# A change to a kernel

A Trainium2 kernel in raw Bass. Each change is traced through the code before it is run; then its result is given, and at the end why.

## The inputs

From the reference program:

~~~python
D_MODEL = 1024
BATCH = 1
SEQ = 512
DEPTH = 1
PLE_DIM = 256
D_FF = 2816
N_HEADS = 8
N_KV_HEADS = 2
HEAD_DIM = 64
HEADS_PER_GROUP = N_HEADS // N_KV_HEADS
NSA_WIDTH = N_HEADS * HEAD_DIM
KV_WIDTH = N_KV_HEADS * HEAD_DIM
S5_WIDTH = D_MODEL - NSA_WIDTH
S5_GROUP = 16
S5_GROUPS = S5_WIDTH // S5_GROUP
S5_STATE = 64
CMP_LEN = 32
CMP_STRIDE = 16
CMP_HIDDEN = 256
SEL_BLOCK = 64
SEL_TOPK = 16
WINDOW = 512
Q_BLOCK = 128
ROPE_THETA = 10000.0
RMS_EPS = 1e-6
NEG = -1e30
BIG = 1e9
IN_COLS = NSA_WIDTH + 6 * KV_WIDTH + 3 * N_HEADS + S5_WIDTH
DEPTH_2 = 2
D_RG = D_MODEL
RG_HEADS = 8
RG_HEAD_DIM = D_RG // RG_HEADS
D_ML = D_MODEL
ML_HEADS = 4
ML_HEAD_DIM = D_ML // ML_HEADS
D_MIX = D_RG + D_ML
D_IN = 2 * D_RG + 3 * D_ML
CONV_WIDTH = 4
RG_C = 8.0
ML_CHUNK = 128
EPS = 1e-6
_drawn_inputs = setup_inputs
def setup_inputs(seed=0):
    out = dict(first_inputs(seed))
    for name, value in second_inputs(seed + 1).items():
        if name != "x":
            out[name + "_2"] = value
    return out
def setup_inputs(seed=0):
    import zlib
    import numpy as np
    out = dict(_drawn_inputs(seed))
    spreads = {}
    factors = {'norm_ffn1': 2.755,
     'norm_mix': 3.773,
     'cmp_pe_k': 8.0,
     'cmp_pe_v': 3.057,
     's5_a_re': 64.0,
     's5_a_im': 2.874,
     's5_log_dt': 2.899,
     's5_b_re': 4.05,
     's5_b_im': 4.067,
     's5_c_re': 4.102,
     's5_c_im': 4.021,
     's5_b_glu': 8.0,
     'norm_ffn2': 3.112,
     'norm_ple': 6.803,
     'norm_g_2': 8.0,
     'rg_conv_b_2': 5.302,
     'rg_w_a_2': 2.871,
     'rg_b_a_2': 23.766,
     'rg_b_x_2': 8.0,
     'ml_conv_b_2': 8.0,
     'ml_w_if_2': 8.0,
     'ml_norm_g_2': 8.0,
     'final_g_2': 8.15}
    for name, (base, spread) in spreads.items():
        noise = np.random.default_rng([zlib.crc32(name.encode()), seed]).standard_normal(out[name].shape)
        drawn = base * np.exp(spread * noise) if base else spread * noise
        out[name] = jnp.asarray(drawn.astype(out[name].dtype))
    for name, factor in factors.items():
        out[name] = (out[name] * factor).astype(out[name].dtype)
    return out
~~~

## The kernel

This version passes the check below. Parts that the changes do not touch are left out, as marked.

~~~python
from contextlib import ExitStack
import numpy as np
import concourse.bass as bass
from concourse import mybir
ALU = mybir.AluOpType
ACT = mybir.ActivationFunctionType
F32 = mybir.dt.float32
F32R = mybir.dt.float32r
AXX = mybir.AxisListType.X
P = 128
T = 512
KD = 8
NEG = -1e30
EPS = 1e-6
VEC_COLS = [
    ("norm_ffn1", 8), ("norm_mix", 8), ("norm_ffn2", 8), ("norm_ple", 8), ("norm_final", 8),
    ("a_re", 16), ("a_im", 16), ("log_dt", 16), ("s5_d", 4), ("b_glu", 4), ("pe_k", 16), ("pe_v", 16),
    ("norm_g", 16), ("b_ada", 48), ("rg_conv_w", 64), ("rg_conv_b", 16), ("rg_b_a", 16), ("rg_b_x", 16),
    ("rg_lam", 16), ("ml_conv_w", 64), ("ml_conv_b", 16), ("ml_norm_g", 16), ("final_g", 8), ("b_if", 2),
]
VEC_AT = {}
_n = 0
# ... lines 23 to 25 left out
NVEC = _n
CONST_COLS = [("cos", T), ("sin", T), ("ident", P), ("ones", P), ("rot", P), ("causal", P),
              ("cneg", 128), ("c01", 128), ("sel_i", P), ("sel_f", P)]
CONST_AT = {}
# ... lines 30 to 33 left out
NCONST = _n
def adas(half, i):
    if half == 0:
        return 2 if i >= 10 else 0
    return 2 if i < 11 else 1
def plan():
    out = []
    def ffn(z):
        for half in range(2):
            for mi in range(11):
                out.extend(("w13" + z, (half * 11 + mi) * 2 + x, 1024, True) for x in range(2))
            out.extend(("w2" + z, half * 8 + m, 1408, True) for m in range(8))
    ffn("a")
    out.extend(("w_inA", c, 1024, True) for c in range(12))
    out.extend((f"w_inV{z}", None, 1024 + 192 * z, True) for z in range(2))
    out.extend((n, c, 1024, False) for n in ("wk1", "wv1") for c in range(4))
    out.extend(("w_glu", m, 512, False) for m in range(4))
    out.extend(("w_out", m, 1024, False) for m in range(8))
    ffn("b")
    out.extend(("w_pg", m, 1024, True) for m in range(8))
    for l in range(2):
        for part in (0, 2, 1):
            out.extend(("w_in2", 40 * l + 8 * part + m, 1024, True) for m in range(8))
        out.extend(("ml_wqk", 4 * l + c, 1024, False) for c in range(4))
        out.extend(("ml_wv", 2 * l + c, 1024, False) for c in range(2))
        out.extend(("ml_wvT", 2 * l + c, 1024, False) for c in range(2))
        for h in range(4):
            out.extend(("w_in2", 40 * l + 8 * part + 2 * h + j, 1024, True) for part in (3, 4) for j in range(2))
        out.extend(("w_out2", 16 * l + c, 1024, True) for c in range(16))
    return out
class Queue:
    def __init__(self, sem):
        self.sem, self.n, self.ops, self.seen = sem, 0, [], {}
    def wait(self, *tokens):
        for t in tokens:
            if t is None:
                continue
            if isinstance(t, list):
                self.wait(*t)
                continue
            sem, value = t
            if self.seen.get(id(sem), 0) < value:
                self.seen[id(sem)] = value
                self.ops.append(lambda e, s=sem, v=value: e.wait_ge(s, v))
    def __call__(self, fn, *tokens, sig=True):
        self.wait(*tokens)
        if sig:
            self.n += 1
            self.ops.append(lambda e: fn(e).then_inc(self.sem, 1))
            return (self.sem, self.n)
        self.ops.append(fn)
        return None
    @property
    def last(self):
        return (self.sem, self.n)
def program(nc, D, out):
    ctx = ExitStack()
    with ctx:
        def sem(name):
            return ctx.enter_context(nc.semaphore(name))
        at = [0]
        base = (nc.sbuf_base + 31) // 32 * 32
        def place(name, offset, n, dt=F32):
            return nc.alloc_sbuf_tensor_at(name, [P, n], dt, offset=base + 4 * offset)
        def sb(name, n, dt=F32):
            at[0] += (n + 7) // 8 * 8
            return place(name, at[0] - (n + 7) // 8 * 8, n, dt)
        def tiles_(t):
            return t[:, :].rearrange("p (k t) -> p k t", t=T)
        H = tiles_(sb("H", KD * T))
        at_hn = at[0]
        HNH, HNL = tiles_(sb("HNH", KD * T, F32R)), tiles_(sb("HNL", KD * T, F32R))
        HX = place("HX", at_hn, 2 * KD * T)
        TMPf = sb("TMP", 4 * T)
        TMP = tiles_(TMPf)
        SQf = sb("SQ", 2 * T)
        SQ = tiles_(SQf)
        ACC = sb("ACC", T)[:, :]
        RSf = sb("RS", 2 * T)
        RS, RR = RSf[:, 0:T], RSf[:, T:2 * T]
        CONST = sb("CONST", NCONST)
        VEC = sb("VEC", NVEC)
        MOD = sb("MOD", 48)
        GS = sb("GS", 40)
        LA = sb("LA", 6 * 16)
        NAR = 20800
        at_ar = at[0]
        AR = sb("AR", NAR)
        NSLOT, SLOT = 3, 1408
        RAW = sb("RAW", NSLOT * SLOT)
        NW = 3
        WHI, WLO = sb("WHI", NW * SLOT, F32R), sb("WLO", NW * SLOT, F32R)
        assert base + 4 * at[0] <= 229344, at[0]
        HIDH, HIDL = tiles_(place("HIDH", at_ar + 7168, 11 * T, F32R)), tiles_(place("HIDL", at_ar + 7168 + 11 * T, 11 * T, F32R))
        YRH, YRL = tiles_(place("YRH", at_ar + 8224, 8 * T, F32R)), tiles_(place("YRL", at_ar, 8 * T, F32R))
        PS = [ctx.enter_context(nc.psum_tensor(f"PS{b}", [P, T], F32)) for b in range(8)]
        def const(name):
            a, w = CONST_AT[name]
            return CONST[:, a:a + w]
        def vec(name, i=None, n=1):
            a, w = VEC_AT[name]
            return VEC[:, a:a + w] if i is None else VEC[:, a + i:a + i + n]
        COS, SIN, IDENT, ONES, ROT = (const(n) for n in ("cos", "sin", "ident", "ones", "rot"))
# ... lines 137 to 169 left out
        def ahead():
            k = asked[0]
            while len(got) < len(order) and len(got) < k + 3 and slot_free[len(got) % NSLOT] is not None:
                if order[len(got)][3] and w_free[nsplit[0] % NW] is None:
                    break
                fetch()
        def ask(name, i, split):
            k = asked[0]
            assert order[k][0] == name and order[k][1] == i and order[k][3] == split, (k, order[k], name, i)
            while len(got) <= k:
                fetch()
            asked[0] += 1
            ahead()
            return got[k]
        def shaped(v, shape):
            if len(shape) == 2:
                return v.rearrange("p (a b) -> p a b", b=shape[1])
            return v
        def chunk(name, i, shape):
            raw, s, tok = ask(name, i, False)
            return shaped(raw, shape), s, tok
        def release(s, *tokens):
            slot_free[s] = list(tokens)
            ahead()
        def wchunk(name, i, k, m=P):
            hi, lo, w, th, tl = ask(name, i, True)
            return shaped(hi, (k, m)), shaped(lo, (k, m)), w, th, tl
        def wrelease(w, *tokens):
            w_free[w] = list(tokens)
            ahead()
        own = [0]
        def load(dst, src, q=sp, *tokens):
            s = sem(f"s_ld{own[0]}")
            own[0] += 1
            q.wait(*tokens)
            q.ops.append(lambda e: e.dma_start(dst, src).then_inc(s, 16))
            return (s, 16)
        banks = [(b, []) for b in range(7)]
        STAT = PS[7]
        def take():
            b, tokens = banks.pop(0)
            pe.wait(*tokens)
            return b
        def give(b, *tokens):
            banks.append((b, list(tokens)))
        def mm(o, l, r, start=True, stop=True, *tokens, sig=False):
            return pe(lambda e: e.matmul(o, l, r, start=start, stop=stop, skip_group_check=True), *tokens, sig=sig)
        def tr(o, i, ident, *tokens, sig=False):
            return pe(lambda e: e.transpose(o, i, ident), *tokens, sig=sig)
        def dense(o, lhs, rhs, wtok, xtoks):
            n = len(lhs)
            t = None
            for k in range(n):
                t = mm(o, lhs[k], rhs[k], k == 0, k == n - 1, wtok if k == 0 else None, xtoks[k], sig=k == n - 1)
            return t
        def dense3(o, w, xh, xl, xt, off=0, n=None, start=True, stop=True):
            hi, lo, _, th, tl = w
            n = n or len(xh)
            for k in range(n):
                mm(o, hi[:, k, :], xh[off + k], start and k == 0, False, th, xt[off + k][0])
                mm(o, lo[:, k, :], xh[off + k], False, False, tl)
            for k in range(n):
                t = mm(o, hi[:, k, :], xl[off + k], False, stop and k == n - 1, xt[off + k][1], sig=k == n - 1)
            return t
        def A(q, o, i, f, *tokens, **kw):
            return q(lambda e: e.activation(o, i, f, **kw), *tokens)
        def TT(q, o, a, b, op, *tokens):
            return q(lambda e: e.tensor_tensor(o, a, b, op), *tokens)
        def TS(q, o, a, s1, s2, op0, op1, *tokens):
            if op1 is None:
                return q(lambda e: e.tensor_scalar(o, a, s1, None, op0), *tokens)
            return q(lambda e: e.tensor_scalar(o, a, s1, s2, op0, op1), *tokens)
        def STT(o, a, s, b, op0, op1, *tokens):
            return dve(lambda e: e.scalar_tensor_tensor(out=o, in0=a, scalar=s, in1=b, op0=op0, op1=op1), *tokens)
        def RECIP(o, i, *tokens):
            return dve(lambda e: e.reciprocal(o, i), *tokens)
        def bc(ap, axis, shape):
            return ap.unsqueeze(axis).to_broadcast(shape)
        M_, A_, S_ = ALU.mult, ALU.add, ALU.subtract
        def everyone():
            return [pe.last, act.last, dve.last, pool.last]
        def ar(at, *shape):
            n = int(np.prod(shape))
            assert at + n <= NAR, (at, shape)
            v = AR[:, at:at + n]
            if len(shape) == 2:
                v = v.rearrange("p (a b) -> p a b", b=shape[1])
            if len(shape) == 3:
                v = v.rearrange("p (a b c) -> p a b c", b=shape[1], c=shape[2])
            return v
# ... lines 260 to 262 left out
        HT = [t_xs[k // 2] for k in range(KD)]
        HNHk, HNLk = [HNH[:, k, :] for k in range(KD)], [HNL[:, k, :] for k in range(KD)]
        sq_free = [None, None]
        acc_free = [None]
        first = {}
        def square(k, acc, tok, scale=1.0):
            if k == 0:
                first[id(acc)] = A(act, acc, H[:, k, :], ACT.Square, tok, acc_free[0], scale=scale)
                return first[id(acc)]
            t = A(act, SQ[:, k % 2, :], H[:, k, :], ACT.Square, tok, sq_free[k % 2], scale=scale)
            sq_free[k % 2] = TT(pool, acc, acc, SQ[:, k % 2, :], A_, t, first[id(acc)], pool.last)
            return sq_free[k % 2]
        stat_free = [None]
        def colsum(acc, tok):
            t = mm(STAT[:, :], ONES, acc, True, True, tok, t_const, stat_free[0], sig=True)
            return t
        def rstd(dst, src, n, *tokens):
            t = TS(dve, dst, src, 1.0 / n, EPS, M_, A_, *tokens)
            back = t
            t = A(act, dst, dst, ACT.Sqrt, t)
            return RECIP(dst, dst, t), back
        rs = {"tok": None, "acc": None}
        def split_x(k, gain, tok, *free):
            h = A(act, HNH[:, k, :], H[:, k, :], ACT.Copy, tok, t_vec, *free, scale=gain)
            l = STT(HNL[:, k, :], H[:, k, :], gain, HNH[:, k, :].bitcast(F32), M_, S_, h)
            return h, l
        def need_rs(*readers):
            if rs["acc"] is not None:
                t = colsum(ACC, rs["acc"])
                rs["acc"] = None
                rs["tok"], stat_free[0] = rstd(RS, STAT[:, :], 1024.0, t, *readers)
                acc_free[0] = t
            return rs["tok"]
        def next_norm(name, xt, free):
            def post(m):
                t = square(m, ACC, HT[m])
                xt[m] = split_x(m, vec(name, m), HT[m], free())
                if m == KD - 1:
                    rs["acc"] = t
            return post
        CB = ar(5120, 1024)
        ada_at = [0]
        ada_c = []
        def ada_start(t):
            t_c = load(CB, D["c"].partition_broadcast(P), act, t)
            t_cs = A(act, STMP[:, 0:1024], CB, ACT.Silu, t_c, t)
            ada_c.append(dve(lambda e: e.tensor_copy(CB, STMP[:, 0:1024]), t_cs))
            return ada_c[0]
        ada_sem = [sem(f"s_ada{i}") for i in range(2)]
        ada_free = [[], []]
        def ada():
            c = ada_at[0]
            ada_at[0] += 1
            w = STMP[:, 1024 * (c % 2):1024 * (c % 2) + 1024]
            pool.wait(ada_free[c % 2], ada_c)
            pool.ops.append(lambda e: e.dma_start(w, D["w_ada"][c]).then_inc(ada_sem[c % 2], 16))
            t = dve(lambda e: e.tensor_tensor_reduce(
                out=w, in0=w, in1=CB, scale=1.0, scalar=0.0, op0=M_, op1=A_,
                accum_out=MOD[:, c:c + 1]), (ada_sem[c % 2], 16 * (c // 2 + 1)), ada_c)
            ada_free[c % 2] = [t]
        tmp_free = [[], [], [], []]
        HIDHk, HIDLk = [HIDH[:, k, :] for k in range(11)], [HIDL[:, k, :] for k in range(11)]
        def ffn(w13, w2, xt, post, pre=None, side=lambda half, i: None):
            hid_free = pre
            for half in range(2):
                hidt = []
                for mi in range(11):
                    bs = []
                    for z in range(2):
                        w = wchunk(w13, (half * 11 + mi) * 2 + z, 8)
                        b = take()
                        t = dense3(PS[b][:, :], w, HNHk, HNLk, xt)
                        wrelease(w[2], t)
                        bs.append((b, t))
                    x13[0] = t
                    q = mi % 3
                    r = need_rs()
                    (bA, tA), (bB, tB) = bs
                    d = TT(dve, TMP[:, q, :], PS[bA][:, :], RS, M_, r, tA, tmp_free[q])
                    give(bA, d)
                    a = A(act, TMP[:, q, :], TMP[:, q, :], ACT.Silu, d)
                    d = TT(dve, TMP[:, q, :], TMP[:, q, :], PS[bB][:, :], M_, a, tB)
                    give(bB, d)
                    h = A(act, HIDH[:, mi, :], TMP[:, q, :], ACT.Copy, d, hid_free)
                    l = TT(dve, HIDL[:, mi, :], TMP[:, q, :], HIDH[:, mi, :].bitcast(F32), S_, h)
                    tmp_free[q] = [l]
                    hidt.append((h, l))
                    side(half, mi)
                for m in range(KD):
                    w = wchunk(w2, half * 8 + m, 11)
                    b = take()
                    t = dense3(PS[b][:, :], w, HIDHk, HIDLk, hidt)
                    wrelease(w[2], t)
                    d = TT(dve, TMP[:, 3, :], PS[b][:, :], RS, M_, t, tmp_free[3])
                    give(b, d)
                    HT[m] = STT(H[:, m, :], TMP[:, 3, :], 0.5, H[:, m, :], M_, A_, d, HT[m])
                    tmp_free[3] = [HT[m]]
                    if half:
                        post(m)
                    side(half, 11 + m)
                hid_free = t
            return t
        x13 = [None]
        TC, TSN = ar(0, 16, P), ar(2048, 16, P)
        SBr, SBi = ar(4096, 4, P), ar(4608, 4, P)
        CR, CI = ar(5120, 16, 32), ar(5632, 16, 32)
        CpR, CpI = ar(6144, 16, 32), ar(6656, 16, 32)
        U = ar(7168, 4, T)
        SMALL = AR[:, 20512:20512 + 256]
        RHO = AR[:, 20784:20800]
        t_sb = load(AR[:, 4096:6144], D["s5_bc"], act)
        def sm(i):
            return SMALL[:, 16 * i:16 * i + 16]
        STMP = ar(18432, 2048)
# ... lines 377 to 446 left out
        def softplus_neg(dst, x):
# ... lines 448 to 455 left out
            for n in (15, 13, 11, 9, 7, 5, 3, 1):
                t = TT(dve, acc, acc, z2, M_, t)
                t = TS(dve, acc, acc, 1.0 / n, None, A_, None, t)
            t = TT(dve, acc, acc, z, M_, t)
            t = TS(dve, t1, x, -1.0, 0.0, M_, ALU.max, t)
            return STT(dst, acc, 2.0, t1, M_, A_, t)
        CA = LA[:, 80:96]
# ... lines 463 to 469 left out
        def side(half, i):
            if half == 0 and i < 10:
                next(params, None)
                next(params, None)
            if (half, i) == (0, 9):
                ada_start(s5_ready)
                t = softplus_neg(CA, vec("rg_lam"))
                ca_ready.append(TS(dve, CA, CA, -8.0, None, M_, None, t))
            for _ in range(adas(half, i)):
                ada()
        xt_mix = [None] * KD
        ffn("w13a", "w2a", xt, next_norm("norm_mix", xt_mix, lambda: x13[0]), side=side)
        t_s5, t_ca = s5_ready[0], ca_ready[0]
        t_pre = everyone()
        S5T = ar(5120, 2, T)
        V_ = AR[:, 9216:13312].rearrange("p (b z j t) -> p b z j t", b=2, z=2, j=2)
        S5X = ar(19456, 2, T)
        Q = ar(13312, 4, T)
        KC, KSL, KW, VCT = (AR[:, 15360 + T * i:15360 + T * (i + 1)] for i in range(4))
        VT = ar(17408, 4, 256)
        GT, GX = ar(18432, 4, 24), ar(18528, 4, 24)
        CM, CS = ar(18624, 32), ar(18656, 32)
        HIDc = ar(18688, 2, 64)
        KCC = ar(18816, 64)
        VC = ar(18880, 128)
        ST4 = ar(19008, 7, 4)
        E1, E2, E3 = ar(19040, 2, 2), ar(19048, 2, 2), ar(19056, 2, 2)
        RT = ar(19064, 4)
        WK2, WV2 = ar(19072, 2, 128), ar(19328, 2, 64)
        PT = HX[:, 0:4096].rearrange("p (h k t) -> p h k t", h=2, k=4)
        XBp = HX[:, 0:1984].rearrange("p (s i g c) -> p s i g c", s=2, i=16, g=2)
        PB = HX[:, 4096:6144].rearrange("p (a t) -> p a t", t=T)
        XAp = HX[:, 4096:5120].rearrange("p (g t) -> p g t", t=T)
        CEf = HX[:, 6144:7168]
        CE = CEf.rearrange("p (a b c) -> p a b c", b=8, c=32)
        PTC = HX[:, 7168:8192].rearrange("p (a b) -> p a b", b=T)
        t_wg = load(AR[:, 19072:19456], D["small_w"], act, t_pre)
        def w_in_tiles():
            for c in range(12):
                w = wchunk("w_inA", c, 8)
                b = take()
                t = dense3(PS[b][:, :], w, HNHk, HNLk, xt_mix)
                wrelease(w[2], t)
                yield b, t, need_rs()
        tiles = w_in_tiles()
        ut = []
        for m in range(4):
            b, t, r = next(tiles)
            a = TT(dve, U[:, m, :], PS[b][:, :], RS, M_, t, r, t_pre)
            give(b, a)
            ut.append(a)
        b = take()
        for j in range(4):
            t = tr(PS[b][:, P * j:P * j + P], RS[:, P * j:P * j + P], IDENT, r, t_const, sig=j == 3)
        t_rt = A(act, RT, PS[b][:, :].rearrange("p (j x) -> p j x", j=4)[:, :, 0], ACT.Copy, t, t_pre)
        give(b, t_rt)
        ot = [None] * 8
        def s5():
            temps = [S5T[:, 0, :], S5T[:, 1, :], S5X[:, 0, :], S5X[:, 1, :]]
            temp_free = [[] for _ in range(4)]
            c_done = [None, None]
            bY = None
            def f4(x):
                return x.rearrange("p (c t) -> p c t", t=P)
            def tables(t16):
                return bc(TC[:, t16, :], 1, [P, 4, P]), bc(TSN[:, t16, :], 1, [P, 4, P])
            def drive(b, j):
                t16 = 2 * b + j
                y4, rows = t16 // 4, slice(32 * (t16 % 4), 32 * (t16 % 4) + 32)
                bR = take()
                tR = mm(PS[bR][:, :], SBr[rows, y4, :], U[rows, y4, :], True, True, ut[y4], t_sb, sig=True)
                bI = take()
                tI = mm(PS[bI][:, :], SBi[rows, y4, :], U[rows, y4, :], True, True, sig=True)
                vr, vi = V_[:, b % 2, 0, j, :], V_[:, b % 2, 1, j, :]
                c4, s4 = tables(t16)
                k1, k2 = 2 * j, 2 * j + 1
                t1, t2 = temps[k1], temps[k2]
                d1 = TT(dve, f4(vr), f4(PS[bR][:, :]), c4, M_, tR, c_done[b % 2], t_s5, t_pre)
                d2 = TT(dve, f4(t1), f4(PS[bI][:, :]), s4, M_, tI, temp_free[k1])
                d3 = TT(dve, f4(vi), f4(PS[bI][:, :]), c4, M_)
                d4 = TT(dve, f4(t2), f4(PS[bR][:, :]), s4, M_, temp_free[k2])
                give(bR, d4)
                give(bI, d3)
                e1 = TT(pool, vr, vr, t1, A_, d1, d2)
                e2 = TT(pool, vi, vi, t2, S_, d3, d4)
                temp_free[k1], temp_free[k2] = [e1], [e2]
                return e1, e2
            def scan(b, c, vt, carry):
                cols = slice(P * c, P * c + P)
                for j in range(2):
                    rho = RHO[:, 2 * b + j:2 * b + j + 1].to_broadcast([P, P])
                    for z in range(2):
                        v = V_[:, b % 2, z, j, cols]
                        ini = 0.0 if c == 0 else E3[:, z, j:j + 1]
                        sc = dve(lambda e, v=v, rho=rho, ini=ini: e.tensor_tensor_scan(
                            out=v, data0=rho, data1=v, initial=ini, op0=M_, op1=A_), vt[j][z], carry)
                if c == 3:
                    return sc, None
                lr_, li_ = V_[:, b % 2, 0, :, P * c + P - 1], V_[:, b % 2, 1, :, P * c + P - 1]
                ce, se = TC[:, 2 * b:2 * b + 2, P - 1], TSN[:, 2 * b:2 * b + 2, P - 1]
                TT(dve, E1[:, 0, :], lr_, ce, M_, sc)
                TT(dve, E1[:, 1, :], lr_, se, M_)
                TT(dve, E2[:, 0, :], li_, se, M_)
                t = TT(dve, E2[:, 1, :], li_, ce, M_)
                TT(dve, E3[:, 0, :], E1[:, 0, :], E2[:, 0, :], S_, t)
                return sc, TT(dve, E3[:, 1, :], E1[:, 1, :], E2[:, 1, :], A_)
            def back(b, j, sc):
                vr, vi = V_[:, b % 2, 0, j, :], V_[:, b % 2, 1, j, :]
                c4, s4 = tables(2 * b + j)
                k1, k2 = 2 * j, 2 * j + 1
                t1, t2 = temps[k1], temps[k2]
                d1 = TT(pool, f4(t1), f4(vr), s4, M_, sc, temp_free[k1])
                d2 = TT(pool, f4(t2), f4(vi), s4, M_, temp_free[k2])
                d3 = TT(pool, f4(vr), f4(vr), c4, M_, d1)
                d4 = TT(pool, f4(vi), f4(vi), c4, M_, d2)
                def add():
                    e1 = TT(dve, vr, vr, t2, S_, d3)
                    e2 = TT(dve, vi, vi, t1, A_, d4)
                    temp_free[k1], temp_free[k2] = [e2], [e1]
                    return e1, e2
                return add
            def read(b, done):
                nonlocal bY
                y4 = b // 2
                if b % 2 == 0:
                    bY = take()
                for j in range(2):
                    t16 = 2 * b + j
                    r = 32 * (t16 % 4)
                    o = PS[bY][r:r + 32, :]
                    mm(o, CpR[:, t16, :], V_[:, b % 2, 0, j, :], True, False, done[j][0])
                    tY = mm(o, CpI[:, t16, :], V_[:, b % 2, 1, j, :], False, True, done[j][1], sig=True)
                c_done[b % 2] = tY
                if b % 2:
                    ot[4 + y4] = STT(U[:, y4, :], U[:, y4, :], vec("s5_d", y4), PS[bY][:, :], M_, A_, tY)
                    give(bY, ot[4 + y4])
            adds = None
            for b in range(9):
                vt = []
                if adds is not None:
                    done = [adds[0](), adds[1]()]
                    yield
                if b < 8:
                    for j in range(2):
                        vt.append(drive(b, j))
                        yield
                if adds is not None:
                    read(b - 1, done)
                if b < 8:
                    carry = None
                    for c in range(4):
                        sc, carry = scan(b, c, vt, carry)
                        yield
                    adds = [back(b, j, sc) for j in range(2)]
                    yield
        s5g = s5()
        def s5_step(n=1):
            for _ in range(n):
                next(s5g, None)
        def rope(b, t, dst, scale, q):
            a = STT(TMP[:, q, :], PS[b][:, :], scale, RS, M_, M_, t, r, tmp_free[q])
            give(b, a)
            b2 = take()
            t2 = mm(PS[b2][:, :], ROT, TMP[:, q, :], True, True, a, t_const, sig=True)
            p1 = TT(pool, dst, TMP[:, q, :], COS, M_, a, t_pre)
            d = TT(dve, TMP[:, q, :], PS[b2][:, :], SIN, M_, t2, p1)
            give(b2, d)
            d2 = TT(pool, dst, dst, TMP[:, q, :], A_, d)
            tmp_free[q] = [d2]
            return d2
        s5_step(2)
        qt_, kt = [], {}
        names = [("q", 0), ("q", 1), ("q", 2), ("q", 3), ("kc", KC), ("ksl", KSL), ("kw", KW), ("vc", VCT)]
        pend = None
        for i, (nm, dst) in enumerate(names):
            b, t, r = next(tiles)
            if pend is not None:
                pend()
            s5_step(3)
            if nm == "vc":
                a = TT(dve, VCT, PS[b][:, :], RS, M_, t, r, t_pre)
# ... lines 651 to 654 left out
                def pend(b=b, t=t, m=dst, i=i):
                    qt_.append(rope(b, t, Q[:, m, :], 0.125, i % 4))
            else:
                def pend(b=b, t=t, d=dst, nm=nm, i=i):
                    kt[nm] = rope(b, t, d, 1.0, i % 4)
        vtt = [None] * 4
# ... lines 661 to 682 left out
        for z, (src, tok, pe_name, wname) in enumerate((("kc", kt["kc"], "pe_k", "wk1"), ("vc", kt["vc"], "pe_v", "wv1"))):
# ... lines 684 to 724 left out
        for qt in range(4):
            ce = CE[:, qt, :, :].rearrange("p (i f) c -> p f i c", f=2)
            for hf in range(2):
                b = take()
                r = slice(64 * hf, 64 * hf + 64)
                for i in range(4):
                    t = mm(PS[b][:, 32 * i:32 * i + 31], Q[r, i, P * qt:P * qt + P], KCC[r, 31 * hf:31 * hf + 31],
                           True, True, qt_[i], kc_t, sig=i == 3)
                v = PS[b][:, 0:128].rearrange("p (h c) -> p h c", c=32)[:, :, 0:31]
                d = TT(dve, ce[:, hf, :, 0:31], v, bc(cneg[:, qt, 0:31], 1, [P, 4, 31]), A_, t, t_z)
                give(b, d)
        CEa = CEf.rearrange("p (a c) -> p a c", c=32)[:, :, 0:31]
        sh = [P, 32, 31]
        t = dve(lambda e: e.tensor_reduce(CM, CEa, AXX, ALU.max), d)
        t = TT(dve, CEa, CEa, bc(CM, 2, sh), S_, t)
        t = A(act, CEa, CEa, ACT.Exp, t)
        for qt in range(4):
            t2 = TT(dve, CE[:, qt, :, 0:31], CE[:, qt, :, 0:31], bc(c01[:, qt, 0:31], 1, [P, 8, 31]), M_, t)
        t = dve(lambda e: e.tensor_reduce(CS, CEa, AXX, A_), t2)
        t = TS(dve, CS, CS, 1e-30, None, ALU.max, None, t)
        t = RECIP(CS, CS, t)
        CS4 = CS.rearrange("p (q h) -> p q h", h=8)
        t = TT(dve, CS4, CS4, GT[:, :, 0:8], M_, t, gt)
        ce_t = TT(dve, CEa, CEa, bc(CS, 2, sh), M_, t)
        s5_step(2)
        xb_done = pe.last
        pt_free = [[xb_done], [xb_done]]
        ptc_free = [None, None]
        p_free = [[xa_free] for _ in range(4)]
        unit = [0]
        for i in range(4):
            for hf in range(2):
                b = take()
                for qt in range(4):
                    t = tr(PS[b][0:31, P * qt:P * qt + P], CE[:, qt, 2 * i + hf, 0:31], IDENT, ce_t, t_const, sig=qt == 3)
                a = A(act, PTC[0:31, hf, :], PS[b][0:31, :], ACT.Copy, t, ptc_free[hf], t_z)
                give(b, a)
                if hf == 0:
                    a0 = a
            bO = take()
            for hf in range(2):
                ptc_free[hf] = mm(PS[bO][64 * hf:64 * hf + 64, :], VC[0:31, 64 * hf:64 * hf + 64], PTC[0:31, hf, :],
                                  True, False, a, a0, vc_t, sig=True)
            work = [(kind, qt, hf) for kind in (1, 2) for qt in range(4) for hf in range(2)]
            ptt = {}
            stage = []
            def scores(kind, qt, hf):
                nk = P * (qt + 1)
                r = slice(64 * hf, 64 * hf + 64)
                K_ = KSL if kind == 1 else KW
                b = take()
                t = mm(PS[b][:, 0:nk], Q[r, i, P * qt:P * qt + P], K_[r, 0:nk], True, True,
                       kt["ksl"], kt["kw"], qt_[i], sig=True)
                u = unit[0] % 4
                unit[0] += 1
                st = ST4[:, u, :]
                d = TT(dve, PS[b][:, nk - P:nk], PS[b][:, nk - P:nk], const("causal"), A_, t)
                d = dve(lambda e: e.tensor_reduce(st[:, 0:1], PS[b][:, 0:nk], AXX, ALU.max, negate=True), d, p_free[u])
                a = A(act, PB[:, u, 0:nk], PS[b][:, 0:nk], ACT.Exp, d, p_free[u], bias=st[:, 0:1], accum_out=st[:, 1:2])
                give(b, a)
                d = RECIP(st[:, 2:3], st[:, 1:2], a)
                d = TT(dve, st[:, 3:4], st[:, 2:3], GT[:, qt, 8 * kind + 2 * i + hf:8 * kind + 2 * i + hf + 1], M_, d, gt)
                return u, TS(dve, PB[:, u, 0:nk], PB[:, u, 0:nk], st[:, 3:4], None, M_, None, d)
            def flip(kind, qt, hf, u, tok):
                b = take()
                for kb in range(qt + 1):
                    t = tr(PS[b][:, P * kb:P * kb + P], PB[:, u, P * kb:P * kb + P], IDENT, tok, sig=kb == qt)
                p_free[u] = [t]
                a = A(act, PT[:, hf, 0:qt + 1, P * qt:P * qt + P],
                      PS[b][:, 0:P * (qt + 1)].rearrange("p (k t) -> p k t", t=P), ACT.Copy, t, pt_free[hf])
                give(b, a)
                ptt[hf] = a
                if qt == 3:
                    for kb in range(4):
                        t = mm(PS[bO][64 * hf:64 * hf + 64, P * kb:T], VT[:, kb, P * (kind - 1) + 64 * hf:P * (kind - 1) + 64 * hf + 64],
                               PT[:, hf, kb, P * kb:T], False, kind == 2 and kb == 3, a, vtt[kb], sig=kb == 3)
                    pt_free[hf] = [t]
                    return t
            for x in work:
                stage.append(x + scores(*x))
                if len(stage) > 3:
                    flip(*stage.pop(0))
                s5_step()
            while stage:
                t = flip(*stage.pop(0))
            ot[i] = A(act, Q[:, i, :], PS[bO][:, :], ACT.Copy, t, pt_free[0], pt_free[1])
            give(bO, ot[i])
        s5_step(100)
        for m in range(4):
            ot[4 + m] = A(act, U[:, m, :], U[:, m, :], ACT.Gelu_apprx_tanh, ot[4 + m])
        sg = []
        for m in range(4):
            w, s, wt = chunk("w_glu", m, (4, P))
            b = take()
            t = dense(PS[b][:, :], [w[:, k, :] for k in range(4)], [U[:, k, :] for k in range(4)], wt, ot[4:8])
            release(s, t)
            a = A(act, TMP[:, m, :], PS[b][:, :], ACT.Sigmoid, t, tmp_free[m], bias=vec("b_glu", m))
            give(b, a)
            sg.append(a)
        for m in range(4):
            ot[4 + m] = TT(dve, U[:, m, :], U[:, m, :], TMP[:, m, :], M_, sg[m], t)
            tmp_free[m] = [ot[4 + m]]
        att_done = everyone()
        xt = [None] * KD
        post = next_norm("norm_ffn2", xt, lambda: att_done)
        rhs = [Q[:, i, :] for i in range(4)] + [U[:, i, :] for i in range(4)]
        for m in range(KD):
            w, s, wt = chunk("w_out", m, (8, P))
            b = take()
            t = dense(PS[b][:, :], [w[:, k, :] for k in range(8)], rhs, wt, ot)
            release(s, t)
            HT[m] = TT(dve, H[:, m, :], PS[b][:, :], H[:, m, :], A_, t, HT[m])
# ... lines 837 to 840 left out
        WP = ar(0, 2, 1024)
        PT_ = ar(2048, 2, T)
# ... lines 843 to 868 left out
        GF = GS[:, 16:24]
# ... lines 870 to 880 left out
        acc_free[0] = [t1, t2]
        for l in range(2):
# ... lines 883 to 900 left out
            Y = ar(0, 8, T)
            XM = ar(4096, 8, 515)
            XR = ar(4096, 8, T)
            XC = ar(8224, 8, T)
# ... lines 905 to 907 left out
            WIF = ar(20512, 24, 8)
            GV = ar(20704, 8, 8)
            ET = ar(20768, 4, 4)
            t_wif = load(AR[:, 20512:20704], D["w_if"][l], act, start)
            def proj(part, m):
                w = wchunk("w_in2", 40 * l + 8 * part + m, 8)
                b = take()
                t = dense3(PS[b][:, :], w, HNHk, HNLk, hnt)
                wrelease(w[2], t)
                return b, t
            def conv(dst, x, kind, m, *tokens):
                cw = lambda i: vec(kind + "_conv_w", 32 * l + 8 * i + m)
                t = TS(dve, dst, x[:, 3:3 + T], cw(3), vec(kind + "_conv_b", 8 * l + m), M_, A_, *tokens)
                for i in range(3):
                    t = STT(dst, x[:, i:i + T], cw(i), dst, M_, A_, t)
                return t
            RX, IX, CX = Q2, K2, XC
            XP = [AR[:, 1024 * z:1024 * z + 515] for z in range(2)]
# ... lines 926 to 932 left out
            def gates(hh, c):
                for z, (dst, bn, lst) in enumerate(((RX, "rg_b_a", rt), (IX, "rg_b_x", itk))):
                    b = take()
                    t = mm(PS[b][:, :], wax[:, z, hh, :], CX[:, hh, :], True, True, c, t_wax, sig=True)
                    a = A(act, dst[:, hh, :], PS[b][:, :], ACT.Sigmoid, t, start, bias=vec(bn, 8 * l + hh))
                    give(b, a)
                    lst.append(a)
                return t
# ... lines 941 to 1038 left out
            GB = XR[0:8, 0, :]
            FE, FC, EE, MM, NM, ZR = (XR[:, i, :] for i in range(1, 7))
# ... lines 1041 to 1063 left out
            WB = [XR[:, 0, :], XR[:, 1, :]]
            SBF = [XR[:, 6, :], XR[:, 7, :]]
# ... lines 1066 to 1098 left out
                def reduce_(j, q, d, a):
                    x = SBF[q][:, P * j:T]
                    mm(PS[bD][:, P * j:T], ONES, x, j == 0, j == 3, d)
                    mm(PS[bN0][:, P * j:T], V2[:, j, 256 * h:256 * h + P], x, j == 0, j == 3, v2t[j][h // 2])
                    t = mm(PS[bN1][:, P * j:T], V2[:, j, 256 * h + P:256 * h + 256], x, j == 0, j == 3, sig=True)
                    s_free[q] = [t]
                    return t
# ... lines 1106 to 1127 left out
            RH = XR
# ... lines 1129 to 1179 left out
        r1, _ = rstd(RS, STAT[:, :], 1024.0, t1)
        OUT = ar(0, 8, T)
        HT = [STT(OUT[:, k, :], H[:, k, :], vec("final_g", k), RS, M_, M_, r1, everyone()) for k in range(KD)]
# ... lines 1183 to 1189 left out
        def play(q):
            def run(e):
                for op in q.ops:
                    op(e)
            return run
# ... lines 1195 to 1199 left out
def _tiles(w, mc):
    k, m = w.shape
    return np.ascontiguousarray(w.reshape(k // P, P, m // mc, mc).transpose(2, 1, 0, 3).reshape(m // mc, P, -1))
def _cols(v):
    return v.reshape(-1, P).T
def _consts():
# ... lines 1206 to 1210 left out
    c["cos"] = np.tile(cos, (4, 1))
# ... lines 1212 to 1217 left out
    tok = np.arange(4)[None, :, None] * P + i[:, None, None]
# ... lines 1219 to 1228 left out
def _layout(I):
    f = np.float32
    A = {}
# ... lines 1232 to 1251 left out
        A[n] = np.concatenate([_tiles(a[512 * k:512 * k + 512], 256) for k in range(4)], 0)
# ... lines 1253 to 1276 left out
    def heads4(a):
        return a.reshape(2, 4, P, 256).transpose(0, 2, 1, 3).reshape(2, P, 1024)
# ... lines 1279 to 1288 left out
    V = {
# ... lines 1290 to 1301 left out
def kernel(**inputs):
    import concourse.bacc as bacc
    from concourse.bass_utils import run_bass_kernel_spmd
    I = {k: np.asarray(v) for k, v in inputs.items()}
    nc = bacc.Bacc("TRN2", target_bir_lowering=False, num_devices=1)
    arrays, D = {}, {}
    for name, a in _layout(I).items():
        arrays[f"in_{name}"] = a
        D[name] = nc.dram_tensor(f"in_{name}", a.shape, mybir.dt.from_np(a.dtype), kind="ExternalInput").ap()
    out = nc.dram_tensor("out_0", (P, 8, T), F32, kind="ExternalOutput").ap()
# ... lines 1312 to 1316 left out
~~~

## The check

Each version is built for the chip and then run in the instruction-level simulator with its race detector on. The run must end, and the outputs must be finite and agree with the reference within bounds. A version can fail by a data race, a semaphore race, a deadlock, NaN or inf, wrong values, a read of memory that it has not written, or a refusal by the build. The simulator fills memory that was never written with NaN and refuses most reads of bytes that still belong to an earlier tile.

## Change 1, to the kernel above

~~~diff
--- before.py
+++ after.py
@@ -35,7 +35,7 @@
 def adas(half, i):
     if half == 0:
         return 2 if i >= 10 else 0
-    return 2 if i < 11 else 1
+    return 0 if i > 10 else 3 if i < 8 else 2
 def plan():
     out = []
     def ffn(z):
@@ -481,9 +481,7 @@
         ffn("w13a", "w2a", xt, next_norm("norm_mix", xt_mix, lambda: x13[0]), side=side)
         t_s5, t_ca = s5_ready[0], ca_ready[0]
         t_pre = everyone()
-        S5T = ar(5120, 2, T)
-        V_ = AR[:, 9216:13312].rearrange("p (b z j t) -> p b z j t", b=2, z=2, j=2)
-        S5X = ar(19456, 2, T)
+        V_ = [[ar(at_v, 2, T) for at_v in pair] for pair in ((9216, 10240), (11264, 12288), (5120, 19456))]
         Q = ar(13312, 4, T)
         KC, KSL, KW, VCT = (AR[:, 15360 + T * i:15360 + T * (i + 1)] for i in range(4))
         VT = ar(17408, 4, 256)
@@ -525,9 +523,9 @@
         give(b, t_rt)
         ot = [None] * 8
         def s5():
-            temps = [S5T[:, 0, :], S5T[:, 1, :], S5X[:, 0, :], S5X[:, 1, :]]
-            temp_free = [[] for _ in range(4)]
-            c_done = [None, None]
+            temps = [SQ[:, 0, :], SQ[:, 1, :], RR, ACC]
+            temp_free = [[sq_free[0], sq_free[1], acc_free[0]] for _ in range(4)]
+            c_done = [None] * 3
             bY = None
             def f4(x):
                 return x.rearrange("p (c t) -> p c t", t=P)
@@ -540,11 +538,11 @@
                 tR = mm(PS[bR][:, :], SBr[rows, y4, :], U[rows, y4, :], True, True, ut[y4], t_sb, sig=True)
                 bI = take()
                 tI = mm(PS[bI][:, :], SBi[rows, y4, :], U[rows, y4, :], True, True, sig=True)
-                vr, vi = V_[:, b % 2, 0, j, :], V_[:, b % 2, 1, j, :]
+                vr, vi = V_[b % 3][0][:, j, :], V_[b % 3][1][:, j, :]
                 c4, s4 = tables(t16)
                 k1, k2 = 2 * j, 2 * j + 1
                 t1, t2 = temps[k1], temps[k2]
-                d1 = TT(dve, f4(vr), f4(PS[bR][:, :]), c4, M_, tR, c_done[b % 2], t_s5, t_pre)
+                d1 = TT(dve, f4(vr), f4(PS[bR][:, :]), c4, M_, tR, c_done[b % 3], t_s5, t_pre)
                 d2 = TT(dve, f4(t1), f4(PS[bI][:, :]), s4, M_, tI, temp_free[k1])
                 d3 = TT(dve, f4(vi), f4(PS[bI][:, :]), c4, M_)
                 d4 = TT(dve, f4(t2), f4(PS[bR][:, :]), s4, M_, temp_free[k2])
@@ -559,13 +557,13 @@
                 for j in range(2):
                     rho = RHO[:, 2 * b + j:2 * b + j + 1].to_broadcast([P, P])
                     for z in range(2):
-                        v = V_[:, b % 2, z, j, cols]
+                        v = V_[b % 3][z][:, j, cols]
                         ini = 0.0 if c == 0 else E3[:, z, j:j + 1]
                         sc = dve(lambda e, v=v, rho=rho, ini=ini: e.tensor_tensor_scan(
                             out=v, data0=rho, data1=v, initial=ini, op0=M_, op1=A_), vt[j][z], carry)
                 if c == 3:
                     return sc, None
-                lr_, li_ = V_[:, b % 2, 0, :, P * c + P - 1], V_[:, b % 2, 1, :, P * c + P - 1]
+                lr_, li_ = V_[b % 3][0][:, :, P * c + P - 1], V_[b % 3][1][:, :, P * c + P - 1]
                 ce, se = TC[:, 2 * b:2 * b + 2, P - 1], TSN[:, 2 * b:2 * b + 2, P - 1]
                 TT(dve, E1[:, 0, :], lr_, ce, M_, sc)
                 TT(dve, E1[:, 1, :], lr_, se, M_)
@@ -574,7 +572,7 @@
                 TT(dve, E3[:, 0, :], E1[:, 0, :], E2[:, 0, :], S_, t)
                 return sc, TT(dve, E3[:, 1, :], E1[:, 1, :], E2[:, 1, :], A_)
             def back(b, j, sc):
-                vr, vi = V_[:, b % 2, 0, j, :], V_[:, b % 2, 1, j, :]
+                vr, vi = V_[b % 3][0][:, j, :], V_[b % 3][1][:, j, :]
                 c4, s4 = tables(2 * b + j)
                 k1, k2 = 2 * j, 2 * j + 1
                 t1, t2 = temps[k1], temps[k2]
@@ -597,30 +595,30 @@
                     t16 = 2 * b + j
                     r = 32 * (t16 % 4)
                     o = PS[bY][r:r + 32, :]
-                    mm(o, CpR[:, t16, :], V_[:, b % 2, 0, j, :], True, False, done[j][0])
-                    tY = mm(o, CpI[:, t16, :], V_[:, b % 2, 1, j, :], False, True, done[j][1], sig=True)
-                c_done[b % 2] = tY
+                    mm(o, CpR[:, t16, :], V_[b % 3][0][:, j, :], True, False, done[j][0])
+                    tY = mm(o, CpI[:, t16, :], V_[b % 3][1][:, j, :], False, True, done[j][1], sig=True)
+                c_done[b % 3] = tY
                 if b % 2:
                     ot[4 + y4] = STT(U[:, y4, :], U[:, y4, :], vec("s5_d", y4), PS[bY][:, :], M_, A_, tY)
                     give(bY, ot[4 + y4])
-            adds = None
-            for b in range(9):
-                vt = []
-                if adds is not None:
-                    done = [adds[0](), adds[1]()]
+            vt, adds = {}, {}
+            for b in range(-1, 9):
+                if b + 1 < 8:
+                    vt[b + 1] = []
+                    for j in range(2):
+                        vt[b + 1].append(drive(b + 1, j))
+                        yield
+                if b >= 1:
+                    done = [add() for add in adds.pop(b - 1)]
                     yield
-                if b < 8:
-                    for j in range(2):
-                        vt.append(drive(b, j))
-                        yield
-                if adds is not None:
-                    read(b - 1, done)
-                if b < 8:
+                if 0 <= b < 8:
                     carry = None
                     for c in range(4):
-                        sc, carry = scan(b, c, vt, carry)
+                        sc, carry = scan(b, c, vt[b], carry)
                         yield
-                    adds = [back(b, j, sc) for j in range(2)]
+                    adds[b] = [back(b, j, sc) for j in range(2)]
+                if b >= 1:
+                    read(b - 1, done)
                     yield
         s5g = s5()
         def s5_step(n=1):
@@ -752,63 +750,83 @@
         ptc_free = [None, None]
         p_free = [[xa_free] for _ in range(4)]
         unit = [0]
-        for i in range(4):
+        bOs = {}
+        def compressed(i):
             for hf in range(2):
                 b = take()
                 for qt in range(4):
                     t = tr(PS[b][0:31, P * qt:P * qt + P], CE[:, qt, 2 * i + hf, 0:31], IDENT, ce_t, t_const, sig=qt == 3)
                 a = A(act, PTC[0:31, hf, :], PS[b][0:31, :], ACT.Copy, t, ptc_free[hf], t_z)
                 give(b, a)
-                if hf == 0:
-                    a0 = a
-            bO = take()
-            for hf in range(2):
-                ptc_free[hf] = mm(PS[bO][64 * hf:64 * hf + 64, :], VC[0:31, 64 * hf:64 * hf + 64], PTC[0:31, hf, :],
-                                  True, False, a, a0, vc_t, sig=True)
-            work = [(kind, qt, hf) for kind in (1, 2) for qt in range(4) for hf in range(2)]
-            ptt = {}
-            stage = []
-            def scores(kind, qt, hf):
-                nk = P * (qt + 1)
-                r = slice(64 * hf, 64 * hf + 64)
-                K_ = KSL if kind == 1 else KW
-                b = take()
-                t = mm(PS[b][:, 0:nk], Q[r, i, P * qt:P * qt + P], K_[r, 0:nk], True, True,
-                       kt["ksl"], kt["kw"], qt_[i], sig=True)
-                u = unit[0] % 4
-                unit[0] += 1
-                st = ST4[:, u, :]
-                d = TT(dve, PS[b][:, nk - P:nk], PS[b][:, nk - P:nk], const("causal"), A_, t)
-                d = dve(lambda e: e.tensor_reduce(st[:, 0:1], PS[b][:, 0:nk], AXX, ALU.max, negate=True), d, p_free[u])
-                a = A(act, PB[:, u, 0:nk], PS[b][:, 0:nk], ACT.Exp, d, p_free[u], bias=st[:, 0:1], accum_out=st[:, 1:2])
-                give(b, a)
+                yield
+                ptc_free[hf] = mm(PS[bOs[i]][64 * hf:64 * hf + 64, :], VC[0:31, 64 * hf:64 * hf + 64], PTC[0:31, hf, :],
+                                  False, True, a, vc_t, sig=True)
+        def scores(i, kind, qt, hf):
+            nk = P * (qt + 1)
+            r = slice(64 * hf, 64 * hf + 64)
+            K_ = KSL if kind == 1 else KW
+            b = take()
+            t = mm(PS[b][:, 0:nk], Q[r, i, P * qt:P * qt + P], K_[r, 0:nk], True, True,
+                   kt["ksl"], kt["kw"], qt_[i], sig=True)
+            u = unit[0] % 4
+            unit[0] += 1
+            st = ST4[:, u, :]
+            d = TT(dve, PS[b][:, nk - P:nk], PS[b][:, nk - P:nk], const("causal"), A_, t)
+            d = dve(lambda e: e.tensor_reduce(st[:, 0:1], PS[b][:, 0:nk], AXX, ALU.max, negate=True), d, p_free[u])
+            a = A(act, PB[:, u, 0:nk], PS[b][:, 0:nk], ACT.Exp, d, p_free[u], bias=st[:, 0:1], accum_out=st[:, 1:2])
+            give(b, a)
+            def scale():
                 d = RECIP(st[:, 2:3], st[:, 1:2], a)
                 d = TT(dve, st[:, 3:4], st[:, 2:3], GT[:, qt, 8 * kind + 2 * i + hf:8 * kind + 2 * i + hf + 1], M_, d, gt)
-                return u, TS(dve, PB[:, u, 0:nk], PB[:, u, 0:nk], st[:, 3:4], None, M_, None, d)
-            def flip(kind, qt, hf, u, tok):
-                b = take()
-                for kb in range(qt + 1):
-                    t = tr(PS[b][:, P * kb:P * kb + P], PB[:, u, P * kb:P * kb + P], IDENT, tok, sig=kb == qt)
-                p_free[u] = [t]
-                a = A(act, PT[:, hf, 0:qt + 1, P * qt:P * qt + P],
-                      PS[b][:, 0:P * (qt + 1)].rearrange("p (k t) -> p k t", t=P), ACT.Copy, t, pt_free[hf])
-                give(b, a)
-                ptt[hf] = a
+                return TS(dve, PB[:, u, 0:nk], PB[:, u, 0:nk], st[:, 3:4], None, M_, None, d)
+            return u, scale
+        def flip(i, kind, qt, hf, u, tok):
+            b = take()
+            for kb in range(qt + 1):
+                t = tr(PS[b][:, P * kb:P * kb + P], PB[:, u, P * kb:P * kb + P], IDENT, tok, sig=kb == qt)
+            p_free[u] = [t]
+            a = A(act, PT[:, hf, 0:qt + 1, P * qt:P * qt + P],
+                  PS[b][:, 0:P * (qt + 1)].rearrange("p (k t) -> p k t", t=P), ACT.Copy, t, pt_free[hf])
+            give(b, a)
+            return a
+        def values(i, kind, hf, a):
+            if i not in bOs:
+                bOs[i] = take()
+            for kb in range(4):
+                t = mm(PS[bOs[i]][64 * hf:64 * hf + 64, P * kb:T], VT[:, kb, P * (kind - 1) + 64 * hf:P * (kind - 1) + 64 * hf + 64],
+                       PT[:, hf, kb, P * kb:T], kind == 1 and kb == 0, False, a, vtt[kb], sig=kb == 3)
+            pt_free[hf] = [t]
+        scaled, turned, todo = [], [], []
+        work = [(i, kind, qt, hf) for i in range(4) for kind in (1, 2) for qt in range(4) for hf in range(2)]
+        closing = []
+        for x in work + [None] * 6:
+            if x is not None:
+                scaled.append((x,) + scores(*x))
+            if len(scaled) > 1 or x is None and scaled:
+                y, u, scale = scaled.pop(0)
+                turned.append((y, u, scale()))
+            if len(turned) > 2 or x is None and turned:
+                y, u, tok = turned.pop(0)
+                todo.append((y, flip(*y, u, tok)))
+            if len(todo) > 1 or x is None and todo:
+                (i, kind, qt, hf), a = todo.pop(0)
                 if qt == 3:
-                    for kb in range(4):
-                        t = mm(PS[bO][64 * hf:64 * hf + 64, P * kb:T], VT[:, kb, P * (kind - 1) + 64 * hf:P * (kind - 1) + 64 * hf + 64],
-                               PT[:, hf, kb, P * kb:T], False, kind == 2 and kb == 3, a, vtt[kb], sig=kb == 3)
-                    pt_free[hf] = [t]
-                    return t
-            for x in work:
-                stage.append(x + scores(*x))
-                if len(stage) > 3:
-                    flip(*stage.pop(0))
-                s5_step()
-            while stage:
-                t = flip(*stage.pop(0))
-            ot[i] = A(act, Q[:, i, :], PS[bO][:, :], ACT.Copy, t, pt_free[0], pt_free[1])
-            give(bO, ot[i])
+                    values(i, kind, hf, a)
+                    if kind == 2 and hf == 1:
+                        closing.append((i, compressed(i)))
+            if closing:
+                i, c = closing[0]
+                if next(c, 0) == 0:
+                    closing.pop(0)
+                    ot[i] = A(act, Q[:, i, :], PS[bOs[i]][:, :], ACT.Copy, ptc_free[0], ptc_free[1])
+                    give(bOs[i], ot[i])
+            s5_step()
+        while closing:
+            i, c = closing.pop(0)
+            for _ in c:
+                pass
+            ot[i] = A(act, Q[:, i, :], PS[bOs[i]][:, :], ACT.Copy, ptc_free[0], ptc_free[1])
+            give(bOs[i], ot[i])
         s5_step(100)
         for m in range(4):
             ot[4 + m] = A(act, U[:, m, :], U[:, m, :], ACT.Gelu_apprx_tanh, ot[4 + m])
~~~

### Trace

1. Hunks in order.
   - `adas`: how many `ada()` calls each `side` visit makes in half 1.
   - `V_`: two S5 buffers become three pairs, at AR 9216/10240, 11264/12288 and 5120/19456. `S5T` and `S5X` go.
   - `temps` becomes `SQ[:, 0]`, `SQ[:, 1]`, `RR`, `ACC`, with new starting `temp_free` tokens and three `c_done` entries.
   - `drive`, `scan`, `back`, `read`: `b % 3` indexing.
   - The `s5` loop: drive runs one block earlier, and the order of drive, adds, scan, back and read changes.
   - Attention: one pipeline over 64 units, with `scale`, `flip`, `values`, `compressed` and `bOs` separated. PSUM banks, `PB`, `ST4`, `PT`, `PTC`, `p_free`, `pt_free` and `ptc_free` are touched.

2. `adas`. Half 0 is unchanged: `i` 10 to 18 gives 9 × 2 = 18. Half 1 used to give 22 + 8 = 30. Now `i` 0 to 7 gives 24, and 8, 9, 10 give 6, again 30. The total is 48, which is the width of `MOD`. Each `ada()` still waits `ada_free[c % 2]` before refilling its half of `STMP`.

3. `V_` addresses. Slots 0 and 1 match the old rearrange (9216 + 2048b + 1024z). Slot 2 uses 5120..6144, formerly `S5T`, and 19456..20480, formerly `S5X`. `SBi` ends at 5120, `CpR` begins at 6144, `WV2` ends at 19456 and `SMALL` begins at 20512. Earlier users (`CB`, `CR`, `CI`, `STMP`) are covered by `t_pre`, on which `d1` of `drive` waits. Reuse: block b+1 writes the slot of block b-2, and `read(b - 2)` was issued at the end of iteration b-1 and set `c_done[(b + 1) % 3]` for that slot. This closes.

4. Are the new temps free at their first use? The generator body starts at `s5_step(2)`, after the first `need_rs()`, so `acc_free[0]` is the `colsum` token and `sq_free` holds the Pool tokens of the last squares. `RR` has no printed user here, and anything before `t_pre` is ordered by `d1`. Later, `square` for `norm_ffn2` waits `HT[m]`, a Vector token issued after every S5 add. Entry and exit hold on the printed lines; lines 661 to 724 are partly left out.

5. The new loop by hand, with `temps[0]` = `SQ[:, 0]` as `t1` of j = 0.
   - b = -1: `drive(0, 0)`, `drive(0, 1)`. `temp_free[0]` = [e1 of drive(0,0)].
   - b = 0: `drive(1, 0)`, `drive(1, 1)`. `temp_free[0]` = [e1 of drive(1,0)]. Then four `scan(0, c)`, then `adds[0] = [back(0, j, sc) ...]`. There is no yield after it, because the last yield sits under `if b >= 1`.
   - b = 1: `drive(2, 0)` comes first, and only then `done = [add() for add in adds.pop(b - 1)]`.

6. What does `back(0, 0)` leave in the temps? `d1 = TT(pool, f4(t1), f4(vr), s4, M_, sc, temp_free[k1])` puts vr·sin in `SQ[:, 0]`, and `d2` puts vi·sin in `SQ[:, 1]`. They are read by the deferred closure: `e1 = TT(dve, vr, vr, t2, S_, d3)` and `e2 = TT(dve, vi, vi, t1, A_, d4)`. That closure updates `temp_free`; `back` itself does not. So between `back(0)` and `adds[0]()` the temps hold live data that no token in `temp_free` protects.

7. Does `drive(2, 0)` wait for that data some other way? It writes `t1` with `d2 = TT(dve, f4(t1), f4(PS[bI][:, :]), s4, M_, tI, temp_free[k1])`.
   - `temp_free[0]` is e1 of `drive(1, 0)`, a Pool instruction issued before `back(0)`.
   - `tI` is a matmul on `SBi` and `U`.
   - `d1` just before waits `tR`, `c_done[2]` = None, `t_s5` and `t_pre`.
   - The last scan is earlier on Vector, and `back` waits on it through `sc`. That starts Pool after the scan; it does not hold Vector until Pool finishes.

   The Vector write of `SQ[:, 0]` and the Pool write of the same 512 words by `back(0, 0)` therefore have no order. The Trainium skill's architecture page says the engines run in parallel and synchronize only through semaphores. No yield separates `back(0)` from `drive(2, 0)`, so no rope or attention wait can fall between them. `d4` on `SQ[:, 1]` has the same fault, and j = 1 has it on `RR` and `ACC`.

8. Consequence and other trips. Even if Pool finished first, `adds[0]` would add products of block 2's drive rather than block 0's sines. In a middle trip, b = 4, `back(3)` fills the temps, `read(2)` and a yield follow, then `drive(5)` overwrites them before `adds.pop(3)`. At b = 7 and 8 no drive runs, so those adds are safe. The third `V_` slot allows the earlier drive, but there is only one set of four temps.

9. Attention slots. At iteration n come scores(n), scale(n-1), flip(n-3), and the `todo` pop of n-4. `u = n % 4` needs flip(n-4), issued at iteration n-1 and recorded in `p_free[u]`. `PT[:, hf]` of unit n (qt = 3) is consumed by `values` right after flip(n+1), before flip(n+2) refills it under `pt_free[hf]`. Both rings hold. `scale` closes over each call's own `a`, `st` and `u`.

10. Accumulation in `bOs[i]`. Kind 1, kb = 0 starts with all 512 columns on the 64 rows of `hf`, two whole quadrants; per the Trainium skill's PSUM page the start clears bits only on the quadrants written. Kind 2 and `compressed` add to that. `ot[i]` waits both `ptc_free` tokens, PE matmuls issued after the values, and that page says matmuls complete in program order. The tail: unit 63 is popped at iteration 67, and `compressed(3)` is stepped at 67, 68 and 69, the third ending it, so six `None` suffice. Banks: `bY`, one `bO` and short-lived takes stay within 7. No wait names an increment not yet issued, so these queues show no deadlock.

11. Weighing. The forecast is an unordered pair on the S5 temps: Vector in `drive(2, 0)` against Pool in `back(0, 0)`, present on every schedule and met early in the S5 scan. Wrong values would follow from the same fault, but the race detector should report the race first.

Verdict before the run: it fails with a data race (chance of passing: 3 in 100).

### Result

The version failed with a data race.

~~~text
RaceCondition: Single-core race (core 0)
WRITE(SQ_54) without proper synchronization with prior op WRITE(SQ_54) which is Pool instruction #80, but this WRITE is only synchronized with Pool instructions through #78.
Prior Instruction I-6791 :  PL TensorTensor wait:S[s_pool]>=19 out=[dt.float32@SQ_54_set:[[1024, 128], [1, 512]]] in=[dt.float32@AR_62_set+9216:[[20800, 128], [1, 512]], dt.float32@AR_62_set+2048:[[20800, 128], [0, 4], [1, 128]]] op=AluOpType.mult  update:S[s_pool]++1
Current Instruction I-3729 : DVE TensorTensor wait:S[s_pe]>=82 out=[dt.float32@SQ_54_set:[[1024, 128], [1, 512]]] in=[dt.float32@PS3_set:[[512, 128], [1, 512]], dt.float32@AR_62_set+2560:[[20800, 128], [0, 4], [1, 128]]] op=AluOpType.mult  update:S[s_dve]++1
~~~

## Trying a fix

Step 7 found this: Pool #80 (I-6791, `AR` +9216 times +2048) is `back(0, 0)`'s `d1`; I-3729 (+2560, row 4) is `drive(2, 0)`'s `d2`, ordered only through Pool #78. All four temps need `adds[b - 1]` issued before `drive(b + 1, j)`, whose `temp_free` waits then protect them.

~~~diff
--- before.py
+++ after.py
@@ -604,4 +604,7 @@
             vt, adds = {}, {}
             for b in range(-1, 9):
+                if b >= 1:
+                    done = [add() for add in adds.pop(b - 1)]
+                    yield
                 if b + 1 < 8:
                     vt[b + 1] = []
@@ -609,7 +612,4 @@
                         vt[b + 1].append(drive(b + 1, j))
                         yield
-                if b >= 1:
-                    done = [add() for add in adds.pop(b - 1)]
-                    yield
                 if 0 <= b < 8:
                     carry = None
~~~

Each `add` consumes its temps and renews `temp_free` before `drive(b + 1, j)` writes them; `back(b, j, sc)` then waits for the Pool reads of that drive. The drive still precedes `scan(b, c, ...)`, and three `V_` slots still suffice, since `read(b - 2)` is issued an iteration earlier. Bank and yield counts stay the same. What remains is a hidden fault: left-out users of `SQ`, `RR` or `ACC`, or the attention pipeline, whose rings and PSUM order recount as sound. Chance of passing: 87 in 100.

The patched version passed the check.

The pass confirms the order in which the adds precede the drive, on all four temps, and cures the fault; the patched version was not run on a chip. The patch gives up one overlap: Vector now waits for Pool's `back(b - 1)` before `drive(b + 1)` rather than after it. A second set of four temps, 2048 more words, would be another place to mend if room were made for it, with one set for `drive` and the other for `back`; sets chosen by `b % 2` would not do, since `drive(b + 1)` and `back(b - 1)` would share one. This was not tried. Left-out users of `SQ`, `RR` and `ACC` stay unread.

## Why change 1 failed

The deciding rule comes from the message and the Trainium skill's architecture page: engines are ordered only by semaphores. Before the change there was also one set of temps, but `done = [adds[0](), adds[1]()]` ran ahead of `drive`, so its Vector tokens stood in `temp_free`. A chip would be harmed: one buffer holds two live products, so either write order spoils a sum (not run).

The trace in hindsight. The forecast was right. Steps 5 to 7 decided it: they named the buffer, both writers and the unrenewed `temp_free[0]`. Recounted and holding: 18 + 30 = 48 `ada()` calls; slot bounds 5120, 6144, 19456 and 20480; unit 63 popped at iteration 67, with stepping at 67, 68 and 69 inside the six extra trips. Step 8's wrong sums were not reached by the failing run. Step 4 leaned in part on left-out lines. The failing result itself settles only the temps. The patched version passes with no other hunk changed, so the attention pipeline, bank counts and third `V_` slot of steps 3, 9 and 10 stand in the simulator, though no run tested them alone.

To carry over. When a producer is moved ahead of a deferred consumer, count the scratch buffers as well as the data buffers, and check that the deferred read, whose token frees the scratch, is issued before the scratch is written again, and that the new write waits for that token.
